# A change to a kernel

A Trainium2 kernel in raw Bass. Each change is traced through the code before it is run; then its result is given, and at the end why.

## The inputs

From the reference program:

~~~python
D_MODEL = 1024
BATCH = 1
SEQ = 256
DEPTH = 2
D_FF = 3 * D_MODEL
FFN_CONV = 3
N_BRANCH = 3
LRU_WIDTH = D_MODEL // 2
LRU_BLOCKS = 8
LRU_BLOCK_DIM = LRU_WIDTH // LRU_BLOCKS
LRU_CONV = 4
LRU_C = 8.0
DIFF_HEADS = 4
DIFF_HEAD_DIM = D_MODEL // 16
DIFF_WIDTH = DIFF_HEADS * 2 * DIFF_HEAD_DIM
ROT_DIM = DIFF_HEAD_DIM // 4
ROPE_THETA = 500000.0
Q_BLOCK = 128
RWKV_HEAD_DIM = 64
RWKV_WIDTH = D_MODEL // 2
RWKV_HEADS = RWKV_WIDTH // RWKV_HEAD_DIM
DECAY_LORA = 64
AAA_LORA = 64
GATE_LORA = 128
MV_LORA = 32
RWKV_COLS = 3 * RWKV_WIDTH + DECAY_LORA + AAA_LORA + GATE_LORA
NORM_EPS = 1e-6
SUBLN_EPS = 1e-5
GN_EPS = 64e-5
O_LX = N_BRANCH * D_MODEL
O_LY = O_LX + LRU_WIDTH
O_Q = O_LY + LRU_WIDTH
O_K = O_Q + DIFF_WIDTH
O_V = O_K + DIFF_WIDTH
O_RW = O_V + DIFF_WIDTH
IN_COLS = O_RW + RWKV_COLS
kernel_name = "hybrid_rglru_diffattn_rwkv7_adaln_block"
~~~

The reference program's inputs, by name, type and shape:

~~~text
x: float32 [1, 256, 1024]
c: float32 [1, 1024]
positions: int32 [1, 256]
w_mod: float32 [2, 1024, 6144]
b_mod: float32 [2, 6144]
norm1_g: float32 [2, 1024]
norm2_g: float32 [2, 1024]
final_g: float32 [1024]
w_in: float32 [2, 1024, 7424]
w_merge_a: float32 [2, 512, 1024]
w_merge_b: float32 [2, 512, 1024]
w_merge_c: float32 [2, 512, 1024]
w_out: float32 [2, 1024, 1024]
lru_conv_w: float32 [2, 4, 512]
lru_conv_b: float32 [2, 512]
lru_wa: float32 [2, 8, 64, 64]
lru_ba: float32 [2, 8, 64]
lru_wx: float32 [2, 8, 64, 64]
lru_bx: float32 [2, 8, 64]
lru_lambda: float32 [2, 512]
diff_lq1: float32 [2, 64]
diff_lk1: float32 [2, 64]
diff_lq2: float32 [2, 64]
diff_lk2: float32 [2, 64]
diff_subln_g: float32 [2, 128]
rwkv_mu: float32 [2, 1792]
rwkv_w0: float32 [2, 512]
rwkv_w2: float32 [2, 64, 512]
rwkv_a0: float32 [2, 512]
rwkv_a2: float32 [2, 64, 512]
rwkv_g2: float32 [2, 128, 512]
rwkv_kk: float32 [2, 512]
rwkv_ka: float32 [2, 512]
rwkv_rk: float32 [2, 8, 64]
rwkv_lnx_g: float32 [2, 512]
rwkv_lnx_b: float32 [2, 512]
rwkv_v0: float32 [1, 512]
rwkv_v1: float32 [1, 1024, 32]
rwkv_v2: float32 [1, 32, 512]
rwkv_vmu: float32 [1, 32]
ffn_up: float32 [2, 1024, 6144]
ffn_conv_w: float32 [2, 3, 6144]
ffn_conv_b: float32 [2, 6144]
ffn_down: float32 [2, 3072, 1024]
~~~

## The kernel

This version passes the check below. Parts that the changes do not touch are left out, as marked.

~~~python
import math
from contextlib import ExitStack
import numpy as np
import concourse.bass as bass
from concourse import mybir
ALU = mybir.AluOpType
ACT = mybir.ActivationFunctionType
F32 = mybir.dt.float32
F32R = mybir.dt.float32r
I32 = mybir.dt.int32
AX_X = mybir.AxisListType.X
P = 128
D = 1024
S = 256
L = 2
KT = D // P
W = 512
WT = W // P
FT = 3 * D // P
CH = 64
NCH = S // CH
RW, LR, AT, GA, MG, OU, UP, DN, PAIRS = 0, 7, 11, 17, 29, 35, 39, 63, 75
MLP = PAIRS - UP
FIRST = 16
# ... lines 25 to 29 left out
COL, NP = {}, 0
for _n, _w in _NAMES:
    COL[_n] = NP
    NP += _w
(IDENT, BLOCKS, M_LOW, M_UP, M_UPI, M_L1, M_U1, M_U2, M_U4, M_U8, M_U16, M_U32, ROT) = range(13)
# ... lines 35 to 39 left out
WL, WG, WA, WX = 0, 512, 1024, 1536
# ... lines 41 to 62 left out
EMPTIED = _emptied()
# ... lines 64 to 72 left out
        for kind in ("m", "x", "xt"):
# ... lines 74 to 83 left out
def trunk_kernel(nc, wmain, wmod, small, v1v2, params, consts, lqk, x_t, positions, y_t):
    ctx = ExitStack()
    with ctx:
        def sb(name, shape, dt=F32):
            return ctx.enter_context(nc.sbuf_tensor(name, shape, dt))
        def sem(name):
            return ctx.enter_context(nc.semaphore(name))
# ... lines 91 to 93 left out
        mring = sb("mring", [P, 2, D])
        macc = sb("macc", [P, D])
        C = sb("C", [P, NC_])
        PR = sb("PR", [P, L, NP])
        PH = sb("PH", [P, L, 20])
        SW = sb("SW", [P, 2048])
# ... lines 100 to 104 left out
        R = sb("R", [P, 24, S])
# ... lines 106 to 117 left out
        TK = sb("TK", [P, 16, S])
# ... lines 119 to 125 left out
        mod = sb("mod", [P, 12, KT])
        Acol = sb("Acol", [P, KT])
        ones = sb("ones", [P, P])
        sm = sb("sm", [P, 80])
        CSIL, NLAM, N8, SUBG, ONE1 = 0, 8, 10, 18, 20
# ... lines 131 to 133 left out
        ps = ctx.enter_context(nc.psum_tensor("ps", [P, 8, 512], F32))
# ... lines 135 to 138 left out
        ZX, XC, LRA, LRI = TK[:, 0:4, :], TK[:, 4:8, :], TK[:, 8:12, :], TK[:, 12:16, :]
        QK, VR = R[:, 0:8, :], R[:, 8:12, :]
        VF = R[:, 0:4, :]
        AVT = R[:, 12:16, :].rearrange("p a b -> p (a b)").rearrange("p (t w) -> p t w", t=2)
# ... lines 143 to 161 left out
        def mat(i):
            return C[:, i * P:(i + 1) * P]
        def col(l, name, i=0, n=1):
            return PR[:, l, COL[name] + i:COL[name] + i + n]
# ... lines 166 to 173 left out
        def duo(b):
            return ps[:, b, :].rearrange("p (t s) -> p t s", t=2)
        s_w = [sem(f"pair_landed{i}") for i in range(SLOTS)]
        s_m = [sem(f"mod_block_landed{i}") for i in range(2)]
# ... lines 178 to 182 left out
        bank_free = [sem(f"bank_free{i}") for i in range(4)]
        pre_act, pre_dve = sem("preamble_act"), sem("preamble_dve")
        bd_zero = sem("block_diagonals_zeroed")
        mod_used, mod_mm, mod_ready = sem("mod_block_used"), sem("mod_summed"), sem("mod_ready")
        x_sq, x_ss, x_rt = sem("x_squared"), sem("x_summed"), sem("x_rooted")
        h_pre, h_ready = sem("h_scaled"), sem("h_ready")
        step = sem("dve_step")
        astep = sem("act_step")
        zr_up = sem("rwkv_raw_ready")
        lora_z, lora_t, lora_mm, lora_act = sem("lora_shifted"), sem("lora_activated"), sem("lora_products"), sem("lora_read")
        zv_up, zv_ready, vf_moved, v_ready = sem("value_lora_up"), sem("value_lora_shifted"), sem("v_first_moved"), sem("v_ready")
        kk_raw, kk_sq, kk_mm, kk_rt = sem("kk_raw"), sem("kk_squared"), sem("kk_summed"), sem("kk_rooted")
        kk_used = sem("kk_root_used")
        rk_ready, bon_mm, bon_ready = sem("bonus_terms"), sem("bonus_summed"), sem("bonus_ready")
        cc_ready, cm_ready, exps = sem("log_decay_ready"), sem("log_decay_before_ready"), sem("decay_exps")
        feat = sem("rwkv_operands_ready")
        lr_up, xc_ready, lr_mm, lr_act = sem("lru_inputs_ready"), sem("lru_conv_ready"), sem("lru_gates_summed"), sem("lru_gates_ready")
        la_ready, la_act, lq_ready, lq_rt = sem("lru_log_a"), sem("lru_exps"), sem("lru_var"), sem("lru_root")
        ya_ready = sem("ya_ready")
        at_up, rot_mm, rope_mul, qk_ready = sem("qkv_ready"), sem("rotated"), sem("rotated_read"), sem("qk_ready")
        avt_mm, avt_ev = sem("v_turned"), sem("v_by_position")
# ... lines 204 to 209 left out
        t_mm, t_ev, t_init, w1_mm, w1_ev = (sem("solve_products"), sem("solve_read"), sem("solve_begun"),
# ... lines 211 to 215 left out
        gn_mm, gn_c, gn_sq, gn_rt, yc_ready = (sem("norm_summed"), sem("centred"), sem("centred_squared"),
# ... lines 217 to 224 left out
        n_step, n_astep = [0], [0]
        def tick(n):
            n[0] += 1
            return 1
        block = ctx.enter_context(nc.Block())
        @block.sync
        def _(sp):
# ... lines 232 to 275 left out
        def _(pool):
            pool.memset(SW[:, WA:WA + 2 * W], 0.0).then_inc(bd_zero, 1)
            pool.memset(sm[:, ONE1:ONE1 + 1], 1.0).then_inc(bd_zero, 1)
# ... lines 279 to 282 left out
            def mod_blocks(a, b):
                for n in range(a, b):
                    if n >= FIRST + 2:
# ... lines 286 to 296 stand in the diff
                        if tt:
                            pool.wait_ge(t_mm, base + step_no("n", par, 0) + 1)
                        pool.tensor_tensor(Tm[:, par], Nm[:, par], over(mat(M_L1), 4), ALU.mult).then_inc(t_init, 1)
                        pool.wait_ge(t_init, 6 * (2 * l + tt) + 3 * par + 1)
                        pool.tensor_tensor(Tm[:, par], Tm[:, par], over(mat(IDENT), 4), ALU.add).then_inc(t_init, 1)
# ... lines 302 to 316 stand in the diff
                    g = PAIRS * l + MG + 2 + n // 2
                    b = banks_of(g)[n % 2]
                    pool.wait_ge(bank_free[b], EMPTIED[g][b] + 1)
                    if n >= 4:
                        pool.wait_ge(mg_ready, 8 * l + n - 3)
# ... lines 322 to 330 stand in the diff
            act.wait_ge(s_pr, 16)
            act.wait_ge(bd_zero, 6)
            A(sm[:, CSIL:CSIL + 8], PR[:, 0, COL["cc"]:COL["cc"] + 8], ACT.Tanh, scale=0.5).then_inc(pre_act, 1)
            def squares(n):
                for m in range(KT):
                    if n:
                        g = PAIRS * ((n - 1) // 2) + (OU if n % 2 else PAIRS - 4) + m // 2
                        act.wait_ge(bank_free[g % 4], EMPTIED[g][g % 4] + 1)
# ... lines 339 to 361 left out
            for l in range(L):
# ... lines 363 to 381 left out
                base = 10 * l
# ... lines 383 to 420 left out
                for k in range(AT, AT + 6):
                    if l and k == AT:
                        act.wait_ge(v_ready, 2)
# ... lines 424 to 438 stand in the diff
                    while gates_out[0] < done:
                        k = GA + gates_out[0]
                        g = PAIRS * l + k
# ... lines 442 to 444 left out
                        A(G[:, 2 * (k - GA):2 * (k - GA) + 2, :], duo(g % 4), ACT.Tanh, scale=0.5).then_inc(bank_free[g % 4], 1)
# ... lines 446 to 560 left out
        def _(dve):
            V = nc.vector
            def after():
                dve.wait_ge(step, n_step[0])
# ... lines 565 to 572 left out
            def derived():
# ... lines 574 to 605 left out
                for n in range(L):
# ... lines 607 to 612 left out
                    V.tensor_scalar(sm[:, SUBG + n:SUBG + n + 1], col(n, "sub"), 1.0 - lambda_init(n), None, ALU.mult).then_inc(step, tick(n_step))
# ... lines 614 to 618 left out
                    V.tensor_scalar(sm[:, N8 + 4 * n:N8 + 4 * n + 4], sm[:, N8 + 4 * n:N8 + 4 * n + 4], -4.0, None,
# ... lines 620 to 634 stand in the diff
                    dve.wait_ge(s_first[n // 2], 16)
                    block = first_blocks(n // 2)[:, n % 2, :]
                else:
                    dve.wait_ge(s_m[n % 2], 16 * ((n - FIRST) // 2 + 1))
                    block = mring[:, n % 2, :]
                if kt == 0:
                    if u:
                        dve.wait_ge(mod_mm, u)
                    V.tensor_scalar(macc[:, :], block, sm[:, CSIL:CSIL + 1], None, ALU.mult).then_inc(mod_used, 1)
                else:
                    dve.wait_ge(mod_used, n)
                    V.scalar_tensor_tensor(macc[:, :], block, sm[:, CSIL + kt:CSIL + kt + 1], macc[:, :],
                                           ALU.mult, ALU.add).then_inc(mod_used, 1)
            def mod_vector(u):
                dve.wait_ge(mod_mm, u + 1)
                lay = 0 if u < 6 else 1
                V.tensor_tensor(mod[:, u, :], ps[:, 7, 0:8], col(lay, "bmod", 8 * (u % 6), 8), ALU.add).then_inc(mod_ready, 1)
            def mod_unit(u):
                for kt in range(8):
                    mod_block(8 * u + kt)
                mod_vector(u)
            mod_unit(0)
# ... lines 657 to 663 stand in the diff
                if u is None:
                    A_ = gain
                else:
                    dve.wait_ge(mod_ready, u + 1)
                    V.scalar_tensor_tensor(Acol[:, :], mod[:, u, :], 1.0, gain, ALU.add, ALU.mult).then_inc(step, tick(n_step))
# ... lines 669 to 683 left out
            for l in range(L):
                norm(2 * l, col(l, "n1g", 0, 8), 0 if l == 0 else 6)
                if l == 0:
# ... lines 687 to 694 stand in the diff
                shift(G[:, 2:6, :], K_, 4, l, 2)
                after()
                for j in range(4):
# ... lines 698 to 705 stand in the diff
                after()
                for j in range(4):
                    V.tensor_tensor_scan(CUM[:, j, :], C[:, RESET:RESET + S], LD[:, j, :], 0.0, ALU.mult, ALU.add).then_inc(step, tick(n_step))
                for k in (3, 4):
# ... lines 710 to 717 stand in the diff
                V.tensor_copy(mids, cum4[:, :, CH // 2 - 1]).then_inc(step, tick(n_step))
# ... lines 719 to 724 left out
                for j in range(4):
                    V.tensor_scalar(BON[:, j, :], AB[:, j, :], -1.0, col(l, "ka", j), ALU.add, ALU.mult).then_inc(step, tick(n_step))
# ... lines 727 to 734 stand in the diff
                if l:
                    dve.wait_ge(vf_moved, 1)
                shift(G[:, 10:14, :], V_, 4, l, 10)
# ... lines 738 to 743 stand in the diff
                    V.tensor_tensor(YB[0:32, 2, 1:S], zv[:, 0:S - 1], zv[:, 1:S], ALU.subtract).then_inc(step, tick(n_step))
                    V.tensor_scalar(YB[0:32, 2, 0:1], zv[:, 0:1], -1.0, None, ALU.mult).then_inc(step, tick(n_step))
                    after()
                    V.scalar_tensor_tensor(YB[0:32, 2, :], YB[0:32, 2, :], PR[0:32, l, COL["vmu"]:COL["vmu"] + 1], zv,
# ... lines 748 to 751 left out
                    after()
# ... lines 753 to 761 stand in the diff
                V.reciprocal(E[:, :, :], E[:, :, :]).then_inc(step, tick(n_step))
# ... lines 763 to 770 left out
                for b in range(2):
                    V.tensor_tensor(BON[:, 2 * b:2 * b + 2, :], duo(6 + b), V_[:, 2 * b:2 * b + 2, :], ALU.mult).then_inc(bon_ready, 1)
# ... lines 773 to 776 left out
                after()
# ... lines 778 to 785 stand in the diff
                    dve.wait_ge(rot_mm, 4 * l + b + 1)
                    tmp = R[:, 16 + 2 * b:18 + 2 * b, :]
                    qk = QK[:, 2 * b:2 * b + 2, :]
                    V.tensor_tensor(tmp, duo(4 + b), over(SIN[:, :], 2), ALU.mult).then_inc(rope_mul, 1)
                    V.tensor_tensor(qk, qk, over(COS[:, :], 2), ALU.mult).then_inc(step, tick(n_step))
# ... lines 791 to 810 stand in the diff
                        if t != tt:
# ... lines 812 to 816 left out
                        else:
                            V.tensor_tensor(sc[:, c, h0:h0 + 2, :], duo(b), over(C[:, NEG0:NEG0 + 2 * P], 2), ALU.add).then_inc(sc_read, 1)
# ... lines 819 to 824 left out
                def weights(tt):
# ... lines 826 to 833 left out
                    after()
# ... lines 835 to 842 stand in the diff
                    V.tensor_scalar(LRA[:, j, :], LRA[:, j, :], 1.0, sm[:, N8 + 4 * l + j:N8 + 4 * l + j + 1], ALU.add, ALU.mult).then_inc(la_ready, 1)
                dve.wait_ge(lr_act, 8 * (l + 1))
                dve.wait_ge(xc_ready, 4 * (l + 1))
                V.scalar_tensor_tensor(XC, LRI, 1.0, XC, ALU.add, ALU.mult).then_inc(step, tick(n_step))
# ... lines 847 to 849 left out
                V.scalar_tensor_tensor(LRA, LRA, 1.0, ZX, ALU.add, ALU.mult).then_inc(lq_ready, 1)
                weights(0)
                dve.wait_ge(lq_rt, l + 1)
                V.scalar_tensor_tensor(LRI, LRA, 0.5, XC, ALU.mult, ALU.mult).then_inc(step, tick(n_step))
                after()
                for j in range(4):
                    V.tensor_tensor_scan(ZX[:, j, :], E[:, j, :], LRI[:, j, :], 0.0, ALU.mult, ALU.add).then_inc(step, tick(n_step))
                after()
                for k in (LR + 2, LR + 3):
                    g = PAIRS * l + k
                    dve.wait_ge(bank_free[g % 4], EMPTIED[g][g % 4] + 1)
# ... lines 861 to 878 stand in the diff
                            V.tensor_tensor(Mm[:, par], quad(b), over(mat(M_UP), 4), ALU.mult).then_inc(t_ev, 1)
                        elif kind == "n":
                            V.tensor_tensor(Nm[:, par], quad(b), over(mat(M_LOW), 4), ALU.mult).then_inc(t_ev, 1)
                        elif kind == "nt":
                            V.tensor_tensor(TTm[:, 2 * tt + par], quad(b), over(mat(M_U1), 4), ALU.mult).then_inc(t_ev, 1)
                        elif kind == "m":
                            V.tensor_tensor(Mm[:, par], quad(b), over(mat(LEVELS[v]), 4), ALU.mult).then_inc(t_ev, 1)
# ... lines 886 to 893 stand in the diff
                for n in range(8):
                    dst = (RKm if n % 2 == 0 else RBm)[:, n // 2]
                    dve.wait_ge(rb_mm, 8 * l + n + 1)
                    V.tensor_tensor(dst, quad(4 + n % 4), over(mat(M_UPI), 4), ALU.mult).then_inc(rb_ev, 1)
                for c in range(NCH):
                    tt, rows = c // 2, slice(64 * (c % 2), 64 * (c % 2) + 64)
                    if c:
                        dve.wait_ge(u_mm, 3 * l + c)
                        V.tensor_tensor(WY[rows, tt, :], ps[rows, 4, :], WY[rows, tt, :], ALU.add).then_inc(u_ready, 1)
# ... lines 903 to 926 left out
                for b in range(2):
                    dve.wait_ge(gn_mm, 4 * l + 1 + b)
                    o = AB[:, 2 * b:2 * b + 2, :]
                    V.scalar_tensor_tensor(o, duo(4 + b), -1.0 / 64, o, ALU.mult, ALU.add).then_inc(gn_c, 1)
# ... lines 931 to 933 left out
                for j in range(4):
                    V.tensor_scalar(AB[:, j, :], AB[:, j, :], col(l, "lng", j), col(l, "lnb", j), ALU.mult, ALU.add).then_inc(step, tick(n_step))
                after()
# ... lines 937 to 944 stand in the diff
                dve.wait_ge(mod_ready, u + 1)
                V.tensor_scalar(sm[:, FH:FH + 8], mod[:, u, :], 0.5, None, ALU.mult).then_inc(step, tick(n_step))
# ... lines 947 to 989 left out
                def hidden_low(i, q):
                    dve.wait_ge(gh_ready, i * 4 + (FT * l + q + 1))
                    V.tensor_tensor(GL[:, bass.ds(i * 4 + q, 1), :], TP[:, q % 2:q % 2 + 1, :],
                                    GH[:, bass.ds(i * 4 + q, 1), :].bitcast(F32), ALU.subtract).then_inc(g_ready, 1)
                def up_tile(i, q, first=False):
                    low(i, q + 2)
                    taps(i, q)
                    if not (first and q < 2):
# ... lines 998 to 1024 stand in the diff
                for r in range(3):
                    for q in range(4):
                        n = FT + 4 * r + q + 2
# ... lines 1028 to 1040 stand in the diff
                residuals(g1, mod[:, u, :])
            norm(4, col(0, "fg", 0, 8), None)
        @block.tensor
        def _(pe):
            MM = nc.tensor.matmul
            def mod_sum(u):
                pe.wait_ge(mod_used, 8 * (u + 1))
                if u:
                    pe.wait_ge(mod_ready, u)
                for j in range(KT):
                    i = MM(ps[:, 7, j:j + 1], macc[:, j * P:(j + 1) * P], sm[:, ONE1:ONE1 + 1], start=True, stop=True)
                i.then_inc(mod_mm, 1)
# ... lines 1053 to 1075 left out
            for l in range(L):
                ones_sum(2 * l)
                if l == 0:
                    mod_sum(0)
                    mod_sum(1)
                product(l, 0, H, wait_h=16 * l)
                for k in range(1, 4):
                    product(l, k, H)
                pe.wait_ge(s_par, 48)
# ... lines 1085 to 1091 stand in the diff
                        last = MM(duo(4 + 2 * i + j // 2)[:, j % 2, :], SW[rows, WL + j * P:WL + (j + 1) * P], YA[rows, 0, :],
                                  start=True, stop=True)
# ... lines 1094 to 1096 left out
                pe.wait_ge(lora_act, 10 * l + 4)
                for j in range(4):
# ... lines 1099 to 1107 stand in the diff
                    for i in range(KT):
                        last = MM(ps[0:32, 6, 0:S], V1[:, i, :], H[:, i, :], start=(i == 0), stop=(i == KT - 1))
# ... lines 1110 to 1115 stand in the diff
                    product(l, LR + 1, H)
                else:
                    product(l, LR, H)
                    product(l, LR + 1, H)
                pe.wait_ge(kk_sq, l + 1)
                pe.wait_ge(lora_act, 10 * l + 10)
                for b in range(2):
                    last = MM(ps[:, 4 + b, :], mat(BLOCKS), E[:, 2 * b:2 * b + 2, :], start=True, stop=True)
                last.then_inc(kk_mm, 1)
                product(l, LR + 2, H)
                product(l, LR + 3, H)
                pe.wait_ge(rk_ready, 4 * (l + 1))
# ... lines 1128 to 1165 stand in the diff
                    for _ in range(n):
                        k, r = divmod(filled[0], 16)
                        m, i = divmod(r, 8)
                        g = PAIRS * l + GA + k
# ... lines 1170 to 1176 left out
                def scores(n):
# ... lines 1178 to 1180 left out
                    for i in range(nh):
                        h = h0 + i
                        last = MM(ps[:, SCORE_BANK[n], i * nk:(i + 1) * nk], QK[rows, h, t * P:(t + 1) * P], QK[rows, 4 + h, 0:nk],
# ... lines 1184 to 1186 left out
                pe.wait_ge(qk_ready, 4 * (l + 1))
                pe.wait_ge(lr_act, 8 * (l + 1))
# ... lines 1189 to 1194 stand in the diff
                scores(4)
# ... lines 1196 to 1200 left out
                for n, (kt, qt) in enumerate(((0, 0), (0, 1), (1, 1))):
# ... lines 1202 to 1215 left out
                for n in range(2):
                    pe.wait_ge(ao_sq, 2 * l + n + 1)
                    MM(ps[:, 5 + n, :], ones[:, :], E[:, 2 * n:2 * n + 2, :], start=True, stop=True).then_inc(as_mm, 1)
                fill(6)
                pe.wait_ge(feat, 4 * (l + 1))
                for n in range(8):
# ... lines 1222 to 1231 stand in the diff
                        last = nc.tensor.transpose(ps[:, 4 + n % 4, j * P:(j + 1) * P], src[:, j, t * P:(t + 1) * P], mat(IDENT))
                    last.then_inc(tk_mm, 1)
                fill(7)
# ... lines 1235 to 1240 stand in the diff
                        if kind in ("ak", "n", "nt"):
                            if kind != "nt":
                                if tt == 0:
                                    pe.wait_ge(tk_ev, 8 * l + 8)
                                else:
# ... lines 1246 to 1251 stand in the diff
                        elif kind == "m":
                            if v == 0:
                                pe.wait_ge(t_init, 6 * (2 * l + tt) + 3 * par + 3)
                                pe.wait_ge(w1_ev, 2 * l + tt + 1)
                            else:
                                pe.wait_ge(t_ev, base + step_no("x", par, v - 1) + 1)
# ... lines 1258 to 1294 left out
                for n in range(8):
                    tt, par = n // 4, (n // 2) % 2
# ... lines 1297 to 1353 left out
                for b in range(2):
                    pe.wait_ge(o_ev, 2 * (l + 1))
                    MM(ps[:, 4 + b, :], mat(BLOCKS), AB[:, 2 * b:2 * b + 2, :], start=True, stop=True).then_inc(gn_mm, 1)
# ... lines 1357 to 1359 left out
                merge(3, YB)
# ... lines 1361 to 1369 stand in the diff
                pe.wait_ge(mg_ready, 8 * (l + 1))
# ... lines 1371 to 1373 left out
                g0 = PAIRS * l + UP
                def passes(out, n, m, k, high, low, start, stop):
                    at = slice((m * KT + k) * P, (m * KT + k + 1) * P)
# ... lines 1377 to 1379 left out
                def up(i, q, first=False):
                    g = g0 + q
                    b = g % 4
                    pe.wait_ge(bank_free[b], i + EMPTIED[g][b])
                    for m in range(2):
                        pe.wait_ge(lo_ready, i * 8 + (2 * (MLP * l + q) + m + 1))
                        for k in range(KT):
                            if first and q == 0 and m == 0:
                                pe.wait_ge(hl_ready, KT * l + k + 1)
                            last = passes(ps[:, b, m * S:(m + 1) * S], q, m, k, HH[:, k, :], HL[:, k, :], k == 0, k == KT - 1)
# ... lines 1390 to 1411 stand in the diff
                    if first:
                        emptied(g, b)
                    for m in range(2):
                        pe.wait_ge(lo_ready, i * 8 + (2 * (MLP * l + FT + q) + m + 1))
                        for k in range(KT):
                            if first and q == 0 and m == 0:
                                pe.wait_ge(g_ready, FT * l + k + 1)
                            at = k if first else bass.ds(i * 8 + k, 1)
                            last = passes(ps[:, b, m * S:(m + 1) * S], q, m, k, GH[:, at, :], GL[:, at, :],
                                          first and m == 0 and k == 0, False)
                        last.then_inc((half_done, pair_done)[m], 1)
# ... lines 1423 to 1441 stand in the diff
           diff_subln_g, rwkv_mu, rwkv_w0, rwkv_w2, rwkv_a0, rwkv_a2, rwkv_g2, rwkv_kk, rwkv_ka, rwkv_rk, rwkv_lnx_g,
# ... lines 1443 to 1454 left out
    for l in range(L):
# ... lines 1456 to 1462 left out
        up = blocks(ffn_up[l])
# ... lines 1464 to 1515 left out
~~~

## The check

Each version is built for the chip and then run in the instruction-level simulator with its race detector on. The run must end, and the outputs must be finite and agree with the reference within bounds. A version can fail by a data race, a semaphore race, a deadlock, NaN or inf, wrong values, a read of memory that it has not written, or a refusal by the build. The simulator fills memory that was never written with NaN and refuses most reads of bytes that still belong to an earlier tile.

## Change 1, to the kernel above

~~~diff
--- before.py
+++ after.py
@@ -286,11 +286,11 @@
                         pool.wait_ge(mod_used, n - 1)
                     pool.dma_start(mring[:, n % 2, :], wmod[n]).then_inc(s_m[n % 2], 16)
             for l in range(L):
-                if l == 0:
-                    mod_blocks(FIRST, 34)
+                m0 = FIRST + 48 * l
+                mod_blocks(m0 + 2 * l, m0 + 18)
                 for tt in range(2):
-                    if l == 0 and tt:
-                        mod_blocks(34, 38)
+                    if tt:
+                        mod_blocks(m0 + 18, m0 + 26)
                     base = NSTEP * (2 * l + tt)
                     for par in range(2):
                         pool.wait_ge(t_ev, base + step_no("n", par, 0) + 1)
@@ -302,15 +302,12 @@
                         pool.wait_ge(t_ev, base + step_no("nt", par, 0) + 1)
                         pool.tensor_tensor(TTm[:, 2 * tt + par], TTm[:, 2 * tt + par], over(mat(IDENT), 4),
                                            ALU.add).then_inc(t_init, 1)
-                if l == 0:
-                    mod_blocks(38, 40)
+                mod_blocks(m0 + 26, m0 + 32)
                 pool.wait_ge(zy_ev, 4 * (l + 1))
                 pool.wait_ge(yb_ready, 2 * (l + 1))
                 for c in range(3):
                     gf = sm[:, GF:GF + 12].rearrange("p (j c) -> p j c", c=3)[:, :, c]
                     pool.tensor_tensor(GM[c], along(gf, P), over(mat(BLOCKS), 4), ALU.mult).then_inc(gm_ready, 1)
-                if l == 0:
-                    mod_blocks(40, 42)
                 for n in range(8):
                     m = 2 * (n % 4)
                     br = 1 + n // 4
@@ -322,9 +319,7 @@
                     pool.tensor_tensor(H[:, m:m + 2, :], H[:, m:m + 2, :], G[:, 8 * br + m:8 * br + m + 2, :],
                                        ALU.add).then_inc(mg_ready, 1)
                 if l == 0:
-                    mod_blocks(42, 88)
-                else:
-                    mod_blocks(88, 96)
+                    mod_blocks(48, 66)
         @block.scalar
         def _(act):
             A = nc.scalar.activation
@@ -424,15 +419,15 @@
                     g = PAIRS * l + k
                     act.wait_ge(pair_done, g + 1)
                     A(R[:, 2 * (k - AT):2 * (k - AT) + 2, :], duo(g % 4), ACT.Identity).then_inc(bank_free[g % 4], 1)
-                for t in range(2):
-                    act.wait_ge(avt_mm, 2 * l + t + 1)
-                    A(AVT[:, t, :], ps[:, 4 + t, :], ACT.Copy).then_inc(avt_ev, 1)
                 act.wait_ge(feat, 4 * (l + 1))
                 for i in range(2):
                     for j in range(4):
                         act.wait_ge(lr_mm, 4 * l + 2 * i + j // 2 + 1)
                         A((LRA if i == 0 else LRI)[:, j, :], duo((4 if i == 0 else 6) + j // 2)[:, j % 2, :], ACT.Tanh, scale=0.5,
                           bias=PH[:, l, 12 + 4 * i + j:13 + 4 * i + j]).then_inc(lr_act, 1)
+                for t in range(2):
+                    act.wait_ge(avt_mm, 2 * l + t + 1)
+                    A(AVT[:, t, :], ps[:, 4 + t, :], ACT.Copy).then_inc(avt_ev, 1)
                 gates_out = [0]
                 def gates(point):
                     done = int(FILLED[point]) if point < len(FILL) else 12
@@ -620,15 +615,6 @@
                                     ALU.mult).then_inc(step, tick(n_step))
                 after()
                 dve.wait_ge(pre_act, 6)
-            def mod_loop_block(i, kt):
-                dve.wait_ge(s_m[kt % 2], i * 64 + 16 * (20 - FIRST // 2 + kt // 2 + 1))
-                if kt == 0:
-                    dve.wait_ge(mod_mm, i + 5)
-                    V.tensor_scalar(macc[:, :], mring[:, 0, :], sm[:, CSIL:CSIL + 1], None, ALU.mult).then_inc(mod_used, 1)
-                else:
-                    dve.wait_ge(mod_used, i * 8 + (40 + kt))
-                    V.scalar_tensor_tensor(macc[:, :], mring[:, kt % 2, :], sm[:, CSIL + kt:CSIL + kt + 1], macc[:, :],
-                                           ALU.mult, ALU.add).then_inc(mod_used, 1)
             def mod_block(n):
                 u, kt = divmod(n, 8)
                 if n < FIRST:
@@ -657,7 +643,7 @@
             mod_unit(1)
             beside = [FIRST]
             def mod_beside(n):
-                for _ in range(n if beside[0] < 40 else 0):
+                for _ in range(n):
                     mod_block(beside[0])
                     beside[0] += 1
             def norm(n, gain, u):
@@ -687,8 +673,7 @@
                     derived()
                 dve.wait_ge(bank_free[(PAIRS * l) % 4], EMPTIED[PAIRS * l][(PAIRS * l) % 4] + 1)
                 shift(G[:, 0:2, :], YA[:, 0:2, :], 2, l, 0, lora_z)
-                if l == 0:
-                    mod_beside(2)
+                mod_beside(2)
                 for k in (1, 2):
                     g = PAIRS * l + k
                     dve.wait_ge(bank_free[g % 4], EMPTIED[g][g % 4] + 1)
@@ -698,8 +683,7 @@
                     V.tensor_scalar(KK[:, j, :], K_[:, j, :], col(l, "kk", j), None, ALU.mult).then_inc(kk_raw, 1)
                 if l:
                     V.tensor_copy(VF, V_).then_inc(vf_moved, 1)
-                if l == 0:
-                    mod_beside(2)
+                mod_beside(2)
                 dve.wait_ge(lora_act, 10 * l + 8)
                 V.tensor_scalar(AB[:, :, :], AB[:, :, :], 0.5, 0.5, ALU.mult, ALU.add).then_inc(step, tick(n_step))
                 V.tensor_scalar(LD, LD, -0.5 * EM05, -0.5 * EM05, ALU.mult, ALU.add).then_inc(step, tick(n_step))
@@ -710,8 +694,7 @@
                     g = PAIRS * l + k
                     dve.wait_ge(bank_free[g % 4], EMPTIED[g][g % 4] + 1)
                 shift(G[:, 6:10, :], R_, 4, l, 6)
-                if l == 0:
-                    mod_beside(2)
+                mod_beside(2)
                 after()
                 cum4 = CUM.rearrange("p j (c t) -> p (j c) t", t=CH)
                 mids = sm[:, MIDS:MIDS + 16]
@@ -727,8 +710,7 @@
                 after()
                 V.scalar_tensor_tensor(K_, BON[:, :, :], 1.0, K_, ALU.add, ALU.mult).then_inc(step, tick(n_step))
                 after()
-                if l == 0:
-                    mod_beside(2)
+                mod_beside(2)
                 for k in (5, 6):
                     g = PAIRS * l + k
                     dve.wait_ge(bank_free[g % 4], EMPTIED[g][g % 4] + 1)
@@ -738,6 +720,7 @@
                 after()
                 for j in range(4):
                     V.scalar_tensor_tensor(BON[:, j, :], R_[:, j, :], col(l, "rk", j), K_[:, j, :], ALU.mult, ALU.mult).then_inc(rk_ready, 1)
+                mod_vector(6 * l + 2)
                 if l:
                     dve.wait_ge(zv_up, 2)
                     zv, zd = RT[0:32, :], Acol
@@ -753,9 +736,7 @@
                     V.tensor_tensor(E[:, :, :], E[:, :, :], VF, ALU.mult).then_inc(v_ready, 1)
                     dve.wait_ge(v_ready, 1)
                     V.tensor_tensor(V_, V_, E[:, :, :], ALU.add).then_inc(v_ready, 1)
-                if l == 0:
-                    mod_vector(2)
-                    mod_beside(2)
+                mod_beside(2)
                 dve.wait_ge(kk_rt, 2 * (l + 1))
                 V.tensor_scalar(E[:, :, :], E[:, :, :], 1e-12, None, ALU.max).then_inc(step, tick(n_step))
                 after()
@@ -778,8 +759,21 @@
                 V.tensor_tensor(AB[:, :, :], AB[:, :, :], LRI, ALU.mult).then_inc(feat, 1)
                 dve.wait_ge(exps, 4 * l + 4)
                 V.scalar_tensor_tensor(KK[:, :, :], KK[:, :, :], -1.0, LRA, ALU.mult, ALU.mult).then_inc(feat, 1)
-                if l == 0:
-                    mod_beside(2)
+                mod_beside(2)
+                for k in (LR, LR + 1):
+                    g = PAIRS * l + k
+                    dve.wait_ge(bank_free[g % 4], EMPTIED[g][g % 4] + 1)
+                for j in range(4):
+                    V.tensor_scalar(XC[:, j, :], ZX[:, j, :], col(l, "cw", 12 + j), col(l, "cb", j), ALU.mult, ALU.add).then_inc(step, tick(n_step))
+                for d in (1, 2, 3):
+                    after()
+                    for j in range(4):
+                        i = V.scalar_tensor_tensor(XC[:, j, d:S], ZX[:, j, 0:S - d], col(l, "cw", 4 * (3 - d) + j), XC[:, j, d:S],
+                                                   ALU.mult, ALU.add)
+                        if d == 3:
+                            i.then_inc(xc_ready, 1)
+                        else:
+                            i.then_inc(step, tick(n_step))
                 for b in range(4):
                     g = PAIRS * l + AT + b
                     dve.wait_ge(bank_free[g % 4], EMPTIED[g][g % 4] + 1)
@@ -791,20 +785,6 @@
                     after()
                     dve.wait_ge(rope_mul, 4 * l + b + 1)
                     V.tensor_tensor(qk, qk, tmp, ALU.add).then_inc(qk_ready, 1)
-                for k in (LR, LR + 1):
-                    g = PAIRS * l + k
-                    dve.wait_ge(bank_free[g % 4], EMPTIED[g][g % 4] + 1)
-                for j in range(4):
-                    V.tensor_scalar(XC[:, j, :], ZX[:, j, :], col(l, "cw", 12 + j), col(l, "cb", j), ALU.mult, ALU.add).then_inc(step, tick(n_step))
-                for d in (1, 2, 3):
-                    after()
-                    for j in range(4):
-                        i = V.scalar_tensor_tensor(XC[:, j, d:S], ZX[:, j, 0:S - d], col(l, "cw", 4 * (3 - d) + j), XC[:, j, d:S],
-                                                   ALU.mult, ALU.add)
-                        if d == 3:
-                            i.then_inc(xc_ready, 1)
-                        else:
-                            i.then_inc(step, tick(n_step))
                 def read_scores(tt):
                     sc = S0 if tt == 0 else S1
                     for n, (t, c, h0, nh) in enumerate(SCORES):
@@ -835,8 +815,7 @@
                     for h in range(4):
                         V.scalar_tensor_tensor(sc[:, 0, h, :], sc[:, 1, h, :], sm[:, LSUM + 4 + h:LSUM + 5 + h], sc[:, 0, h, :],
                                                ALU.mult, ALU.add).then_inc(p_ready, 1)
-                if l == 0:
-                    mod_beside(2)
+                mod_beside(2)
                 read_scores(0)
                 for j in range(4):
                     dve.wait_ge(lr_act, 8 * l + j + 1)
@@ -861,18 +840,18 @@
                 for j in range(4):
                     V.tensor_tensor(YA[:, j, :], YA[:, j, :], ZX[:, j, :], ALU.mult).then_inc(ya_ready, 1)
                 read_scores(1)
-                if l == 0:
-                    mod_beside(2)
+                mod_beside(2)
                 weights(1)
                 for n, b in enumerate((7, 4)):
                     dve.wait_ge(as_rt, 2 * l + n + 1)
                     e = E[:, 2 * n:2 * n + 2, :]
                     V.scalar_tensor_tensor(YB[:, 2 * n:2 * n + 2, :], duo(b), sm[:, SUBG + l:SUBG + l + 1], e,
                                            ALU.mult, ALU.mult).then_inc(yb_ready, 1)
-                if l == 0:
-                    mod_vector(3)
+                mod_vector(6 * l + 3)
                 for tt in range(2):
                     base = NSTEP * (2 * l + tt)
+                    if tt:
+                        mod_vector(6 * l + 4)
                     for n, (kind, par, v, b) in enumerate(STEPS):
                         dve.wait_ge(t_mm, base + n + 1)
                         if kind == "ak":
@@ -886,8 +865,8 @@
                         elif kind == "x":
                             T_ = TTm[:, 2 * tt + par]
                             V.tensor_tensor(T_, T_, quad(b), ALU.add).then_inc(t_ev, 1)
-                            if l == 0 and par == 1 and v:
-                                mod_beside(1)
+                            if par == 1 and v:
+                                mod_beside(2)
                         else:
                             T_ = Tm[:, par]
                             V.tensor_tensor(T_, T_, quad(b), ALU.add).then_inc(t_ev, 1)
@@ -937,8 +916,7 @@
                 V.tensor_tensor(AB[:, :, :], AB[:, :, :], BON[:, :, :], ALU.add).then_inc(step, tick(n_step))
                 after()
                 V.tensor_tensor(AB[:, :, :], AB[:, :, :], GG[:, :, :], ALU.mult).then_inc(yc_ready, 1)
-                if l == 0:
-                    mod_vector(4)
+                mod_vector(6 * l + 5)
                 for p in (4, 5):
                     gated(p)
                 u = 2 if l == 0 else 8
@@ -998,27 +976,11 @@
                         hidden_low(i, q - 2)
                     if not (first and q < 1):
                         product(i, q - 1)
-                if l == 0:
-                    beside = [(0, 1), (2, 3), (4,), (5,), (6,), (7,), (), ()]
-                    for q in range(8):
-                        up_tile(0, q, True)
-                        for kt in beside[q]:
-                            mod_block(40 + kt)
-                    mod_vector(5)
-                    with dve.Fori(1, 3) as i:
-                        for q in range(8):
-                            up_tile(i * 2, q)
-                            for kt in beside[q]:
-                                mod_loop_block(i, kt)
-                        dve.wait_ge(mod_mm, i + 6)
-                        V.tensor_tensor(mod[:, bass.ds(i + 5, 1), :], ps[:, 7, 0:8].unsqueeze(1),
-                                        PR[:, 1, bass.ds(i * 8 + (COL["bmod"] - 8), 8)].unsqueeze(1), ALU.add).then_inc(mod_ready, 1)
-                else:
+                for q in range(4):
+                    up_tile(0, q, True)
+                with dve.Fori(1, FT // 4) as i:
                     for q in range(4):
-                        up_tile(0, q, True)
-                    with dve.Fori(1, FT // 4) as i:
-                        for q in range(4):
-                            up_tile(i, q)
+                        up_tile(i, q)
                 hidden_low(0, FT - 2)
                 product(0, FT - 1)
                 hidden_low(0, FT - 1)
@@ -1028,13 +990,12 @@
                         if n < MLP:
                             low(0, n)
                         if l == 0:
-                            if q == 0 and r:
-                                mod_vector(7 + r)
-                            mod_block(8 * (8 + r) + 2 * q)
-                            mod_block(8 * (8 + r) + 2 * q + 1)
-                        elif r < 2:
-                            mod_block(88 + 4 * r + q)
-                mod_vector(10 if l == 0 else 11)
+                            if (r, q) == (1, 0):
+                                mod_vector(6)
+                            if r < 2:
+                                mod_beside(2)
+                if l == 0:
+                    mod_vector(7)
                 u = 5 if l == 0 else 11
                 dve.wait_ge(mod_ready, u + 1)
                 g1 = PAIRS * l + PAIRS - 4
@@ -1085,7 +1046,7 @@
                 pe.wait_ge(s_sw, 80 * (l + 1))
                 pe.wait_ge(lora_t, 3 * l + 3)
                 pe.wait_ge(x_rt, 2 * l + 1)
-                pe.wait_ge(mod_ready, 2 if l == 0 else 11)
+                pe.wait_ge(mod_ready, 6 * l + 2)
                 for i in range(2):
                     rows = slice(64 * i, 64 * i + 64)
                     for j in range(4):
@@ -1099,9 +1060,8 @@
                     last = MM(duo(4 + j // 2)[:, j % 2, :], SW[:, WG + j * P:WG + (j + 1) * P], YA[:, 1, :], start=True, stop=True)
                 last.then_inc(lora_mm, 1)
                 product(l, 6, H)
-                if l == 0:
-                    pe.wait_ge(lora_act, 8)
-                    mod_sum(2)
+                pe.wait_ge(lora_act, 10 * l + 8)
+                mod_sum(6 * l + 2)
                 if l:
                     pe.wait_ge(s_v12, 32)
                     pe.wait_ge(lora_act, 10 * l + 8)
@@ -1110,6 +1070,7 @@
                     last.then_inc(zv_up, 1)
                     product(l, LR, H)
                     pe.wait_ge(zv_ready, 1)
+                    pe.wait_ge(mod_ready, 9)
                     for j in range(4):
                         last = MM(duo(6 + j // 2)[:, j % 2, :], V2[0:32, j * P:(j + 1) * P], YB[0:32, 2, :], start=True, stop=True)
                     last.then_inc(zv_up, 1)
@@ -1128,38 +1089,37 @@
                 pe.wait_ge(lora_act, 10 * l + 8)
                 if l:
                     pe.wait_ge(zv_up, 7)
-                else:
-                    pe.wait_ge(mod_ready, 3)
+                pe.wait_ge(mod_ready, 6 * l + 3)
                 for b in range(2):
                     last = MM(ps[:, 6 + b, :], mat(BLOCKS), BON[:, 2 * b:2 * b + 2, :], start=True, stop=True)
                 last.then_inc(bon_mm, 1)
                 for k in range(AT, GA):
                     product(l, k, H)
-                pe.wait_ge(kk_rt, 2 * (l + 1))
-                pe.wait_ge(bon_ready, 2 * (l + 1))
-                for b in range(4):
-                    g = PAIRS * l + AT + b
-                    pe.wait_ge(bank_free[g % 4], EMPTIED[g][g % 4] + 1)
-                    MM(ps[:, 4 + b, :], mat(ROT), QK[:, 2 * b:2 * b + 2, :], start=True, stop=True).then_inc(rot_mm, 1)
+                    b = k - AT - 1
+                    if 0 <= b < 4:
+                        g = PAIRS * l + AT + b
+                        pe.wait_ge(bank_free[g % 4], EMPTIED[g][g % 4] + 1)
+                        if b < 2:
+                            pe.wait_ge(kk_rt, 2 * (l + 1))
+                        else:
+                            pe.wait_ge(bon_ready, 2 * (l + 1))
+                        MM(ps[:, 4 + b, :], mat(ROT), QK[:, 2 * b:2 * b + 2, :], start=True, stop=True).then_inc(rot_mm, 1)
+                for i in range(2):
+                    for h in range(2):
+                        pe.wait_ge(xc_ready, 4 * l + 2 * h + 2)
+                        pe.wait_ge(rope_mul, 4 * l + 2 * i + h + 1)
+                        for j in (2 * h, 2 * h + 1):
+                            last = MM(duo((4 if i == 0 else 6) + h)[:, j % 2, :], SW[:, WA + W * i + j * P:WA + W * i + (j + 1) * P],
+                                      XC[:, j, :], start=True, stop=True)
+                        last.then_inc(lr_mm, 1)
                 for t in range(2):
                     g = PAIRS * l + AT + 4 + t
                     pe.wait_ge(bank_free[g % 4], EMPTIED[g][g % 4] + 1)
                 for t in range(2):
-                    pe.wait_ge(rope_mul, 4 * l + t + 1)
+                    pe.wait_ge(lr_act, 8 * l + 2 * t + 2)
                     for j in range(4):
                         last = nc.tensor.transpose(ps[:, 4 + t, j * P:(j + 1) * P], VR[:, j, t * P:(t + 1) * P], mat(IDENT))
                     last.then_inc(avt_mm, 1)
-                for i in range(2):
-                    for h in range(2):
-                        pe.wait_ge(xc_ready, 4 * l + 2 * h + 2)
-                        if i == 0:
-                            pe.wait_ge(avt_ev, 2 * l + h + 1)
-                        else:
-                            pe.wait_ge(rope_mul, 4 * l + 4)
-                        for j in (2 * h, 2 * h + 1):
-                            last = MM(duo((4 if i == 0 else 6) + h)[:, j % 2, :], SW[:, WA + W * i + j * P:WA + W * i + (j + 1) * P],
-                                      XC[:, j, :], start=True, stop=True)
-                        last.then_inc(lr_mm, 1)
                 filled = [0]
                 def fill(point):
                     n = FILL[point] if point < len(FILL) else 192 - filled[0]
@@ -1189,6 +1149,7 @@
                 scores(0)
                 scores(1)
                 fill(1)
+                pe.wait_ge(avt_ev, 2 * (l + 1))
                 scores(2)
                 scores(3)
                 pe.wait_ge(sc_read, 6 * l + 1)
@@ -1222,10 +1183,10 @@
                     t = n % 2
                     src = (KK, AB, K_, V_)[n // 2]
                     pe.wait_ge(yb_ready, 2 * (l + 1))
-                    if l == 0 and n == 0:
-                        mod_sum(3)
-                    if l == 0 and n == 3:
-                        pe.wait_ge(mod_ready, 4)
+                    if n == 0:
+                        mod_sum(6 * l + 3)
+                    if n == 3:
+                        pe.wait_ge(mod_ready, 6 * l + 4)
                     if n >= 4:
                         pe.wait_ge(tk_ev, 8 * l + n - 3)
                     for j in range(4):
@@ -1235,6 +1196,9 @@
                 for tt in range(2):
                     base = NSTEP * (2 * l + tt)
                     cols = slice(tt * P, (tt + 1) * P)
+                    if tt:
+                        pe.wait_ge(t_ev, base)
+                        mod_sum(6 * l + 4)
                     for n, (kind, par, v, b) in enumerate(STEPS):
                         rows = slice(64 * par, 64 * par + 64)
                         t_ = 2 * tt + par
@@ -1246,6 +1210,8 @@
                                     pe.wait_ge(t_ev, base)
                             else:
                                 pe.wait_ge(t_ev, base + par + 1)
+                            if tt and (kind, par) == ("n", 1):
+                                pe.wait_ge(mod_ready, 6 * l + 5)
                             a, bb = {"ak": (K_, KK), "n": (KK, AB), "nt": (AB, KK)}[kind]
                             for j in range(4):
                                 last = MM(quad(b)[:, j, :], a[rows, j, cols], bb[rows, j, cols], start=True, stop=True)
@@ -1361,9 +1327,8 @@
                 pe.wait_ge(gn_sq, l + 1)
                 for b in range(2):
                     MM(ps[:, 6 + b, :], mat(BLOCKS), E[:, 2 * b:2 * b + 2, :], start=True, stop=True).then_inc(gn_mm, 1)
-                if l == 0:
-                    pe.wait_ge(gn_rt, 2 * (l + 1))
-                    mod_sum(4)
+                pe.wait_ge(gn_rt, 2 * (l + 1))
+                mod_sum(6 * l + 5)
                 pe.wait_ge(yc_ready, l + 1)
                 merge(4, AB)
                 merge(5, AB)
@@ -1390,22 +1355,9 @@
                         last.then_inc((half_done, pair_done)[m], 1)
                 for q in range(4):
                     up(0, q, True)
-                if l == 0:
-                    for q in range(4, 8):
-                        up(0, q)
-                    mod_sum(5)
-                    with pe.Fori(1, 3) as i:
-                        for q in range(8):
-                            up(i * 2, q)
-                        pe.wait_ge(mod_used, i * 8 + 48)
-                        pe.wait_ge(mod_ready, i + 5)
-                        for j in range(KT):
-                            last = MM(ps[:, 7, j:j + 1], macc[:, j * P:(j + 1) * P], sm[:, ONE1:ONE1 + 1], start=True, stop=True)
-                        last.then_inc(mod_mm, 1)
-                else:
-                    with pe.Fori(1, FT // 4) as i:
-                        for q in range(4):
-                            up(i, q)
+                with pe.Fori(1, FT // 4) as i:
+                    for q in range(4):
+                        up(i, q)
                 def down(i, q, first=False):
                     g = PAIRS * l + DN + q
                     b = g % 4
@@ -1423,19 +1375,13 @@
                 for q in range(4):
                     down(0, q, True)
                 if l == 0:
-                    mod_sum(8)
+                    mod_sum(6)
                 pe.wait_ge(g_ready, FT * (l + 1))
                 with pe.Fori(1, 3) as i:
                     for q in range(4):
                         down(i, q)
-                    if l == 0:
-                        pe.wait_ge(mod_used, i * 8 + 72)
-                        pe.wait_ge(mod_ready, i + 8)
-                        for j in range(KT):
-                            last = MM(ps[:, 7, j:j + 1], macc[:, j * P:(j + 1) * P], sm[:, ONE1:ONE1 + 1], start=True, stop=True)
-                        last.then_inc(mod_mm, 1)
-                if l == 1:
-                    mod_sum(11)
+                if l == 0:
+                    mod_sum(7)
             ones_sum(4)
 def kernel(x, c, positions, w_mod, b_mod, norm1_g, norm2_g, final_g, w_in, w_merge_a, w_merge_b, w_merge_c, w_out,
            lru_conv_w, lru_conv_b, lru_wa, lru_ba, lru_wx, lru_bx, lru_lambda, diff_lq1, diff_lk1, diff_lq2, diff_lk2,
~~~

### Trace

1. Hunks in order.
- Pool: `mod_blocks` ranges per layer (mring, s_m, mod_used).
- ACT: the AVT copies move behind the LRU gate reads (banks 4 to 7, avt_ev, lr_act).
- DVE: `mod_loop_block` goes, and `mod_beside` loses its bound and its `l == 0` guards.
- DVE: `mod_vector` becomes `6 * l + 2..5`. The conv block moves ahead of rope (XC, ZX, xc_ready).
- DVE: solve steps take two blocks. The up loop is rolled by 4 in both layers. The down phase holds units 6 and 7.
- PE: `mod_sum` per layer (bank 7), rotations inside the AT loop, gates before the V transposes, and a new avt_ev wait before `scores(2)`.

2. Does DVE consume the blocks in step with the vectors? `beside` starts at 16. Layer 0 has four calls of 2 (16..23), then `mod_vector(2)`. Four more (24..31) precede `mod_vector(3)`. In the solve, `par == 1 and v` holds for v = 1..4 if LEVELS is the five masks M_U2..M_U32. The old code needed at least eight such trips over two tt to reach block 40 for `mod_vector(4)`, so fewer is excluded; LEVELS itself is left out. tt=0 takes 32..39, `mod_vector(4)` stands at the start of tt=1, and tt=1 takes 40..47 ahead of `mod_vector(5)`. Down r=0 takes 48..55, (1,0) does `mod_vector(6)`, and r=1 takes 56..63. Layer 1 starts at 64 = 8*8, so vector 8 follows block 71, and the last block is 95. The counts agree.

3. Does Pool supply them? l=0: 16..33, 34..41, 42..47, 48..65. l=1: m0=64 gives 66..81, 82..89, 90..95. There is no gap or repeat. Each block n from 18 on waits mod_used n-1, so ring slot n%2 was read by block n-2. DVE waits `16 * ((n - FIRST) // 2 + 1)`: n=16 gives 16, n=64 gives 400, n=95 gives 640. Only one DMA per slot semaphore is in flight, which meets the DMA page's rule on shared semaphores.

4. Can Pool's blocks starve its solve work? Block 33 needs mod_used 32, reached before `weights(1)`. In tt=0 Pool finishes its n and nt work, then issues 34. DVE needs 34 at x v=2, by which time nt is past. Block 41 needs mod_used 40, which the end of tt=0 gives, so the tt=1 masks follow. Block 42 is issued after the tt=1 masks, and DVE wants it at the second pair. Block 65 needs 64 uses, given in down r=1, and Pool owes nothing meanwhile. No cycle.

5. macc: a kt=0 block waits `mod_mm, u`. Block 32 waits mod_mm 4, from `mod_sum(3)` at transposes n=0, which needs mod_used 32 and mod_ready 3. Block 40 waits mod_mm 5, from `mod_sum(4)`, which needs `t_ev, base` and mod_ready 4. DVE has finished the tt=0 steps before it blocks in `mod_vector(4)`. Block 48 waits 6, from `mod_sum(5)`, itself waiting mod_used 48. All are met by earlier program points.

6. Down phase. `mod_sum(6)` follows four downs and wants mod_used 56. DVE gives those in r=0, with `low` calls that depend only on the first downs. At (1,0) `low(0, n)` precedes `mod_vector(6)`; PE can pass `mod_sum(6)` and run pair FT+4 without that vector. `mod_sum(7)` comes after the PE loop and wants mod_used 64 and mod_ready 7. Block 56 waits mod_mm 7, already there. `mod_vector(7)` closes the phase, and layer 1's `mod_ready, 6 * l + 2` = 8 follows from it.

7. Bank 7 in the front part. `mod_sum(6l+2)` waits `lora_act, 10 * l + 8`, the eight reads of banks 4..7. In layer 1 the V2 products write banks 6 and 7; does `mod_vector(8)` still read 7? The added `pe.wait_ge(mod_ready, 9)` orders it, and DVE does that vector before the zv_up wait, so zv_ready cannot precede it in a cycle. Can PE sit in `mod_sum(8)` while DVE lacks input for 71? DVE's shown waits there include lora_act and the bank_free waits of pairs 0 to 4, whose products precede it. ACT's order in lines 383-420 is left out. Bonus waits mod_ready 6l+3.

8. Bank 7 in the solve and tail. `mod_sum(4)` writes after all tt=0 steps are read. ("n",1) waits mod_ready 6l+5. STEPS' banks are left out, so whether n par 1 is the first user of bank 7 rests on unseen lines; nt reuses the banks of steps 0 and 1, which fits four first steps on 4..7. `mod_sum(6l+5)` follows gn_rt, the last read of bank 7.

9. Rotations inside the AT loop: b=0..3 at k=12..15, each waiting for its drained pair. Does ACT root kk before draining AT? The feat wait stands right behind the AT drains and the V copies, while DVE needs kk_rt before feat, so kk_rt must be earlier on ACT. The printed lines leave no place between. bon_ready needs only bon_mm and earlier work. Banks 4,5 are freed by kk_rt and 6,7 by bon_ready.

10. Conv before rope: XC=TK[4:8], ZX drained by ACT with LR waits kept. ACT's exponentials are done by `exps, 4 * l + 4`. Readers of XC wait xc_ready. Gates i=0 write banks 4,5 after rope_mul 1,2, and i=1 banks 6,7 after 3,4. ACT overwrites LRA/LRI only after feat 4(l+1), unchanged.

11. V transposes: bank 4 waits lr_act 8l+2 (j=0,1), bank 5 waits 8l+4 (j=2,3). VR drains are waited. ACT copies after all eight gates; PE's transposes need four of them only. No cycle.

12. Do `scores(0)` and `scores(1)` overwrite banks 4 or 5 before ACT copies AVT? They wait lr_act 8(l+1), which no longer implies avt_ev. The new wait stands before `scores(2)`. SCORE_BANK is left out; with 6,7 first the order holds, with 4 first it is a race. The table's existence, where other places write `4 + n % 4`, fits a permuted order, yet no printed line closes it.

13. Consumers of AVT: the attention products come after `avt_ev, 2 * (l + 1)` in PE order, so the data are there.

14. Rolled up loop in layer 0: both engines now use the 4-wide form that layer 1 used. Its indices count with `MLP * l` and `FT * l`, so l=0 fits. mod[:, 6..7] are written before layer 1's norm waits mod_ready 7; residuals use units 2, 5, 8, 11, all ready by count.

15. Weighing: every counted semaphore agrees and no cycle shows. The riskiest access is `scores(0)` against the AVT copy in banks 4 and 5, closed only if SCORE_BANK starts with 6,7; after it comes the bank order of STEPS. A pass is forecast, with a data race as the alternative.

Verdict before the run: it passes the check (chance of passing: 77 in 100).

### Result

The version passed the check.

## Why change 1 passed

A near version deadlocked:

~~~text
DeadlockException: Deadlock detected!
simulate(): machine quiescent with 31 timeline(s) still parked — deadlock:
  core 0 I-1312: parked on SemWait { wait: SyncWait { sync_type: semaphore, id: 143, ant_name: Some("value_lora_up"), wait_mode: sem_ge_imm, wait_value: Some(3), wait_reg: None }, receive_overhead_ns: 8 }
  core 0 I-242: parked on SemWait { wait: SyncWait { sync_type: semaphore, id: 120, ant_name: Some("pair_done"), wait_mode: sem_ge_imm, wait_value: Some(84), wait_reg: None }, receive_overhead_ns: 0 }
[cut]
~~~

From that version to this one:

~~~diff
--- before.py
+++ after.py
@@ -721,4 +721,5 @@
                 for j in range(4):
                     V.scalar_tensor_tensor(BON[:, j, :], R_[:, j, :], col(l, "rk", j), K_[:, j, :], ALU.mult, ALU.mult).then_inc(rk_ready, 1)
+                mod_vector(6 * l + 2)
                 if l:
                     dve.wait_ge(zv_up, 2)
@@ -736,5 +737,4 @@
                     dve.wait_ge(v_ready, 1)
                     V.tensor_tensor(V_, V_, E[:, :, :], ALU.add).then_inc(v_ready, 1)
-                mod_vector(6 * l + 2)
                 mod_beside(2)
                 dve.wait_ge(kk_rt, 2 * (l + 1))
~~~

In layer 1 the PE turns the value LoRA through banks 6 and 7, while bank 7 also holds the columns of `mod_sum(8)`. So `pe.wait_ge(mod_ready, 9)` stands before the `V2` products. The ninth increment comes from `mod_vector(8)` on DVE. This version places `mod_vector(6 * l + 2)` after the `rk_ready` loop and before `dve.wait_ge(zv_up, 2)`. Its own wait, `mod_mm` 9, depends on `mod_sum(8)`, which precedes the V work on the PE, so nothing circles back.

In the near version the vector came after the `v_ready` lines. Those need V2's result, V2 needed `mod_ready` 9, and `mod_ready` 9 came only after them. The message fits: a wait on `value_lora_up` for 3, the count that the V2 products' increment most likely gives (1 and 2 being the first product and its read), and a wait on `pair_done` for 84. Pair 83 is `PAIRS + LR + 1`, the product printed right after V2, so the PE had stopped between `product(l, LR, H)` and `product(l, LR + 1, H)`. The message does not show the PE's own wait; `mod_ready` 9 is the likely one.

The deciding rule comes from the code: an awaited increment must not sit behind a wait that needs the waiter's later work.

On a chip. No chip run of this version is shown, and a pass in the simulator leaves that open.

The trace in hindsight. Step 7 decided it, with "DVE does that vector before the zv_up wait"; the near run confirms that this order matters. Step 9 is false in "right behind the AT drains and the V copies": after the change the copies follow the gate reads, and the feat wait directly follows the AT drains. Its place for the kk root is inferred from left-out ACT lines. Steps 8 and 12 rest on the unprinted `STEPS` and `SCORE_BANK`, and step 2 on `LEVELS`. The pass settles these doubts for the simulator's detector only; no printed line closes them. The recounted block ranges, the ring waits of 16, 400 and 640, and the two down rounds hold.

To carry over. When work that shares a PSUM bank is extended to a second layer and gains a wait for its reader, check that the reader's increment precedes, on its own engine, every wait that needs the blocked engine's later products.
